# A change to a kernel

A Trainium2 kernel in raw Bass. Each change is traced through the code before it is run; then its result is given, and at the end why.

## The inputs

From the reference program:

~~~python
D_MODEL = 2048
BATCH = 1
SEQ = 512
DEPTH = 1
DEC_BATCH = 8
DEC_SEQ = 4
PAST_LEN = 4096
PAGE_SIZE = 128
HEAD_DIM = 64
N_ATT_HEADS = 16
N_KV_HEADS = 4
KV_GROUP = N_ATT_HEADS // N_KV_HEADS
ATT_WIDTH = N_ATT_HEADS * HEAD_DIM
N_RWKV_HEADS = 16
RWKV_WIDTH = N_RWKV_HEADS * HEAD_DIM
MIX_WIDTH = ATT_WIDTH + RWKV_WIDTH
ROPE_DIM = HEAD_DIM // 4
ROPE_THETA = 500000.0
MOBA_BLOCK = 256
MOBA_TOPK = 3
Q_BLOCK = 64
D_DECAY_LORA = 64
D_AAA_LORA = 64
D_GATE_LORA = 160
D_FF = 5632
CONV_W = 3
LN_EPS = 1e-5
GN_EPS = 64e-5
NEG_INF = -1e30
DN_ALPHA = (2.0 * DEPTH) ** 0.25
DN_BETA = (8.0 * DEPTH) ** -0.25
K_OFF = ATT_WIDTH
V_OFF = K_OFF + N_KV_HEADS * HEAD_DIM
ATT_END = V_OFF + N_KV_HEADS * HEAD_DIM
RWKV_PROJ = 3 * RWKV_WIDTH + D_DECAY_LORA + D_AAA_LORA + D_GATE_LORA
IN_WIDTH = ATT_END + RWKV_PROJ
kernel_name = "hymba_moba_rwkv7_deepnorm_convffn_step"
~~~

The reference program's inputs, by name, type and shape:

~~~text
x_prompt: float32 [1, 512, 2048]
x_sample: float32 [8, 4, 2048]
cache_k: float32 [1, 320, 128, 4, 64]
cache_v: float32 [1, 320, 128, 4, 64]
page_table: int32 [8, 32]
state_wkv: float32 [1, 8, 16, 64, 64]
state_shift: float32 [1, 8, 3360]
state_conv: float32 [1, 8, 2, 5632]
w_in: float32 [1, 2048, 4896]
w_out: float32 [1, 2048, 2048]
shift_mu: float32 [1, 3360]
w0: float32 [1, 1024]
w2: float32 [1, 64, 1024]
a0: float32 [1, 1024]
a2: float32 [1, 64, 1024]
g2: float32 [1, 160, 1024]
k_k: float32 [1, 1024]
k_a: float32 [1, 1024]
r_k: float32 [1, 1024]
gn_g: float32 [1, 1024]
gn_b: float32 [1, 1024]
ln1_g: float32 [1, 2048]
ln1_b: float32 [1, 2048]
ln2_g: float32 [1, 2048]
ln2_b: float32 [1, 2048]
w_up: float32 [1, 2048, 11264]
conv_w: float32 [1, 3, 5632]
conv_b: float32 [1, 5632]
w_down: float32 [1, 5632, 2048]
~~~

## The kernel

This version passes the check below. Parts that the changes do not touch are left out, as marked.

~~~python
import math
from contextlib import ExitStack
import numpy as np
import concourse.bass as bass
from concourse import mybir
F32 = mybir.dt.float32
I32 = mybir.dt.int32
ALU = mybir.AluOpType
ACT = mybir.ActivationFunctionType
AX = mybir.AxisListType.X
P = 128
D_MODEL = 2048
SEQ = 512
DEC_BATCH = 8
DEC_SEQ = 4
PAST_LEN = 4096
PAGE = 128
HD = 64
N_PAGES = PAST_LEN // PAGE
N_DEC = DEC_BATCH * DEC_SEQ
TOK = SEQ + N_DEC
HALF = TOK // 2
KT = D_MODEL // P
RW_PROJ = 3360
IN_WIDTH = 1536 + RW_PROJ
ATT_TILES = 12
IN_TILES = 39
RW_TILES = IN_TILES - ATT_TILES
LAST_W = IN_WIDTH - (IN_TILES - 1) * P
D_FF = 5632
FT = D_FF // P
SLOTS = 4
DOWN_K = FT // SLOTS
LN_EPS = 1e-5
GN_EPS = 64e-5
NEG = -1e30
ALPHA = 2.0 ** 0.25
DECAY_SCALE = -math.exp(-0.5)
CHUNK = 64
N_CHUNK = SEQ // CHUNK
PAIRS = 8
SCALE = HD ** -0.5
CONST_PARTS = [("ident", 128), ("swap", 128), ("rot", 128), ("headsum", 128), ("ones", 128),
               ("low8", 128), ("lowoff", 128), ("up8", 128), ("up", 128), ("upinc", 128),
               ("causal", 128), ("seg", 512), ("cos", TOK), ("sin", TOK), ("before", 256), ("own", 128)]
CONST_AT = {}
CONST_W = 0
# ... lines 48 to 50 left out
VEC_ROWS = [[("shift_mu", 27), ("w0", 8), ("a0", 8), ("k_k", 8), ("k_a", 8), ("r_k", 8), ("gn_g", 8), ("gn_b", 8)],
# ... lines 52 to 54 left out
VEC_AT = {}
# ... lines 56 to 58 left out
        VEC_AT[_n] = _t * P + _r
        _r += _k
def constants():
# ... lines 62 to 82 left out
    pos = np.concatenate([np.arange(SEQ), np.tile(PAST_LEN + np.arange(DEC_SEQ), DEC_BATCH)]).astype(np.float32)
# ... lines 84 to 96 left out
def hybrid_layer_kernel(nc, x_prompt, x_sample, cache_k, cache_v, page_table, state_wkv, state_shift, state_conv,
# ... lines 98 to 102 left out
    with ctx:
        def sb(name, shape, dt=F32):
            return ctx.enter_context(nc.sbuf_tensor(name, shape, dt))
        def sem(name):
            return ctx.enter_context(nc.semaphore(name))
        XT = sb("XT", [P, KT, TOK])
        W = sb("W", [P, SLOTS, KT * P])
        BIG = sb("BIG", [P, FT * TOK])
        C = sb("C", [P, CONST_W])
        VC = sb("VC", [P, 4 * P])
        ps = ctx.enter_context(nc.psum_tensor("ps", [P, 8, 512], F32))
        shiftT = sb("shiftT", [P, RW_TILES, DEC_BATCH])
        convT = sb("convT", [P, FT, 2 * DEC_BATCH])
        WORK = sb("WORK", [P, 5120])
        def const(name):
            a, n = CONST_AT[name]
            return C[:, a:a + n]
        ident = const("ident")
        ZT = BIG[:, 0:IN_TILES * TOK].rearrange("p (m t) -> p m t", t=TOK)
# ... lines 122 to 128 left out
        def carve(*shape):
            n = math.prod(shape)
            for area in free_areas:
                if area[2] - area[1] >= n:
                    area[1] += n
                    view = area[0][:, area[1] - n:area[1]]
                    if len(shape) > 1:
                        names = "abcd"[:len(shape)]
                        view = view.rearrange(f"p ({' '.join(names)}) -> p {' '.join(names)}", **dict(zip(names, shape)))
                    return view
            raise ValueError(f"no room for {shape}")
        HC = N_CHUNK // 2
        SC = 2
        D3 = BIG[:, 0:8 * TOK].rearrange("p (m t) -> p m t", t=TOK)
        LD, LC, AA, KK, SQ, PX, PY, PN, BON, G = [carve(TOK) for _ in range(10)]
        AB = AA
        LW = carve(3, P)
        AR = carve(HC, 2, P)
        BB, KB, VB = carve(HC, P), carve(HC, P), carve(HC, P)
        Nd, NdT, Lo, AKT, RKT, N4, P1T, P2T, P3T, M4T, GT, R2 = [[carve(SC, P) for _ in range(2)] for _ in range(12)]
        BR, NN, MM, M2, Bx, By, KV = [[carve(2 * SC, P) for _ in range(2)] for _ in range(7)]
        BR = [x.rearrange("p (c w) n -> p c w n", w=2) for x in BR]
        Bx = [x.rearrange("p (c w) n -> p c w n", w=2) for x in Bx]
        By = [x.rearrange("p (c w) n -> p c w n", w=2) for x in By]
        ST = [carve(P), carve(P)]
        WKV = carve(P)
        SVT = sb("SVT", [P, 6, P])
# ... lines 156 to 162 left out
        acc_free = sem("acc_free")
# ... lines 164 to 168 left out
        STEPS = {"solve_dve": ["p2", "p3", "b0", "b1", "b2", "b3", "g"], "solve_pe": ["s3", "n4", "p3", "m", "m2", "m4", "b3", "g"],
                 "solve_act": ["m", "m2", "m4"]}
        def after(name, step, n, s):
            return (n - 1 - s) * len(STEPS[name]) + 2 * STEPS[name].index(step) + s + 1
        shifted, lora_act = sem("shifted"), sem("lora_act")
# ... lines 174 to 178 left out
        S = {n: sem(n) for n in names.split()}
        names = ("sv_in state_in state_out dec_o dec_o_in rec rec_half ot_mm ot_ev "
                 "gn_mu_mm gn_sq gn_var_mm gn_root gn_ev rot_mm rope_ev rope_chain kvt_mm kvt_ev swap_mm kdup_ev qsw_ev qbd_zero qbd_ev kvt_out "
                 "stat_copy sc_mm mask_ev max_ev pexp_ev pnorm_ev pt_mm pt_ev ao_mm ao_ev att_chain "
                 "page_in kt_ev_a kt_ev_d qk_mm sc_ev soft_ev pexpd_ev ptd_mm ptd_ev pv_mm oq_ev oqt_mm of_ev osw_mm dec_ev dec_chain qb_ev gate_chain gn_chain")
# ... lines 184 to 190 left out
        dec_vecs = nc.dram_tensor("dec_vecs", (6, N_DEC, 1024), F32).ap()
        SVT6 = sb("SVT6", [P, 6 * N_DEC])
        HB = sb("HB", [P, 16])
        dec_out = nc.dram_tensor("dec_out", (N_DEC, 1024), F32).ap()
        pages = sb("pages", [1, DEC_BATCH * N_PAGES], I32)
        eps = sb("eps", [P, 2])
        SV = WORK[:, 0:1536].rearrange("p (v t j) -> p v t j", v=6, j=HD)
        SD = WORK[:, 1536:3584].rearrange("p (i j) -> p i j", j=HD)
        OD = WORK[:, 3584:3840].rearrange("p (t i) -> p t i", i=HD)
        SA = WORK[:, 3840:3872]
        E0 = IN_TILES * TOK
        TD = BIG[:, E0:E0 + 2048].rearrange("p (i j) -> p i j", j=HD)
        o_tok = BIG[0:N_DEC, E0:E0 + 1024]
        XC = WORK[:, 3872:3872 + TOK]
        XS = WORK[:, 4416:4416 + TOK]
        F0 = 20 * TOK
        RT = BIG[:, F0:F0 + TOK]
        KVT = WORK[:, 0:2560].rearrange("p (a n) -> p a n", n=512)
        QBD = WORK[:, 2560:3072].rearrange("p (r b q) -> p r b q", r=2, b=DEC_BATCH)
        QSW = WORK[:, 3072:3328].rearrange("p (f n) -> p f n", n=N_DEC)
        KDUP = BIG[:, F0:F0 + 2048].rearrange("p (v t) -> p v t", t=SEQ)
        KC = BIG[:, F0 + 2048:F0 + 2560]
        Q2 = BIG[:, F0 + 2560:F0 + 3584].rearrange("p (f t) -> p f t", t=SEQ)
        VS = BIG[:, F0 + 3584:F0 + 3840].rearrange("p (a d) -> p a d", d=HD)
        PR = [BIG[:, F0 + 3840 + 1280 * j:F0 + 5120 + 1280 * j] for j in range(2)]
        PT = [BIG[:, F0 + 6400 + 1280 * j:F0 + 7680 + 1280 * j] for j in range(2)]
        STAT = WORK[:, 3328:3392].rearrange("p (j k) -> p j k", k=4)
        W2D = W[:, :, :].rearrange("p a n -> p (a n)")
        pg = [W2D[:, 1024 * j:1024 * (j + 1)].rearrange("p (g n) -> p g n", n=256) for j in range(8)]
        SC_W = PAST_LEN + N_DEC
        SCR = BIG[:, F0:F0 + SC_W]
        KTD = [[BIG[:, F0 + 4160 + 1024 * (2 * j + b):F0 + 5184 + 1024 * (2 * j + b)].rearrange("p (r n) -> p r n", n=512)
                for b in range(2)] for j in range(2)]
        PTD = [BIG[:, F0 + 8256 + 512 * j:F0 + 8768 + 512 * j] for j in range(2)]
        PTO = BIG[:, F0 + 9280:F0 + 9408]
        OQ = BIG[:, F0 + 9408:F0 + 9536]
        OF = BIG[:, F0 + 9536:F0 + 9664]
        DS = BIG[:, F0 + 9664:F0 + 9792]
        RK = BIG[:, E0:E0 + 512].rearrange("p (c i j) -> p c i j", c=2, j=16)
        QB = BIG[:, E0 + 512:E0 + 640].rearrange("p (r b q) -> p r b q", r=2, b=2)
        ATT = BIG[:, 0:8 * TOK].rearrange("p (f t) -> p f t", t=TOK)
        HT = BIG[:, :].rearrange("p (f t) -> p f t", t=TOK)
        GPW = SEQ + 2 + DEC_BATCH * (DEC_SEQ + 2)
        GP = [WORK[:, GPW * j:GPW * (j + 1)] for j in range(2)]
        CO = [WORK[:, 2 * GPW + (GPW - 2) * j:2 * GPW + (GPW - 2) * (j + 1)] for j in range(2)]
        co_dec = [WORK[:, 2 * GPW + (GPW - 2) * j + SEQ + 2:2 * GPW + (GPW - 2) * j + SEQ + 2 + 6 * DEC_BATCH]
                  .rearrange("p (b t) -> p b t", t=DEC_SEQ + 2)[:, :, 0:DEC_SEQ] for j in range(2)]
        CVN = WORK[:, 2244:2244 + FT * 18].rearrange("p (f n) -> p f n", n=18)
        LQ = [WORK[:, 3040 + TOK * j:3040 + TOK * (j + 1)] for j in range(2)]
        RS = WORK[:, 4128:4128 + TOK]
        Y = [BIG[:, 2048 * j:2048 * (j + 1)] for j in range(5)]
        CN = BIG[0:18, 10240:10240 + D_FF]
        ROUND_OUT = [10, 10, 10, 9]
        ROUND_UP = [r + 4 for r in ROUND_OUT]
        ROUND_DOWN = [r + 22 for r in ROUND_UP]
# ... lines 246 to 264 left out
        st_v = state_wkv[0].rearrange("b h i j -> (b h) i j")
        wst_v = wkv_sample[0].rearrange("b h i j -> (b h) i j")
        @block.sync
        def _(sp):
# ... lines 269 to 272 left out
            def load_in(tile, u, rnd, width=P):
                sp.wait_ge(w_free[u], rnd + 1)
                sp.dma_start(wt[u][:, :, 0:width], win_v[:, :, bass.ds(tile * P, width)]).then_inc(w_landed[u], 16)
# ... lines 276 to 290 left out
            SMALL = 19
# ... lines 292 to 301 left out
            RWS = 9
            with sp.Fori(0, PAIRS) as p:
# ... lines 304 to 308 left out
                sp.wait_ge(S["sv_ev"], p + 1)
                sp.dma_start(dec_vecs[:, :, cols].rearrange("v t n -> t v n"), SVT[0:N_DEC]).then_inc(S["sv_out"], 16)
                sp.wait_ge(S["wkv_ev"], p + 1)
                for e in range(2):
                    sp.dma_start(wkv_prompt[0, 0, bass.ds(p * 2 + e, 1)].rearrange("h i j -> (h i) j"),
                                 WKV[e * 64:e * 64 + 64, e * 64:e * 64 + 64]).then_inc(stored, 16)
            sp.dma_start(pages[0:1, :], page_table.rearrange("(o b) n -> o (b n)", o=1)).then_inc(S["page_in"], 16)
            sp.wait_ge(S["pair_pool"], PAIRS + 1)
            for i in range(3):
                for u in range(SLOTS):
                    load_in(i * SLOTS + u, u, (7 if u < 3 else 6) + i)
                if i == 0:
                    sp.wait_ge(S["sv_out"], 16 * PAIRS + 16)
                    for v in range(6):
                        for b in range(DEC_BATCH):
                            sp.dma_start(SV[b * 16:b * 16 + 16, v], dec_vecs[v, b * DEC_SEQ:(b + 1) * DEC_SEQ].rearrange("t (h j) -> h t j", j=HD)).then_inc(S["sv_in"], 16)
                    sp.dma_start(SD, st_v[:, 0:32]).then_inc(S["state_in"], 16)
            sp.wait_ge(S["rec_half"], 1)
            sp.dma_start(wst_v[:, 0:32], SD).then_inc(S["state_out"], 16)
            sp.wait_ge(S["state_out"], 16)
            sp.dma_start(SD, st_v[:, 32:64]).then_inc(S["state_in"], 16)
            sp.wait_ge(S["rec_half"], 2)
            sp.dma_start(wst_v[:, 32:64], SD).then_inc(S["state_out"], 16)
            for b in range(DEC_BATCH):
                sp.dma_start(dec_out[b * DEC_SEQ:(b + 1) * DEC_SEQ].rearrange("t (h i) -> h t i", i=HD), OD[b * 16:b * 16 + 16]).then_inc(S["dec_o"], 16)
            sp.wait_ge(S["dec_o"], 16 * DEC_BATCH)
            sp.dma_start(o_tok, dec_out).then_inc(S["dec_o_in"], 16)
# ... lines 336 to 344 left out
            def load(u, rnd, src):
                sp.wait_ge(w_free[u], rnd + 1)
                sp.dma_start(wt[u][:, 0:src.shape[1], :], src).then_inc(w_landed[u], 16)
# ... lines 348 to 370 left out
        def _(pe):
# ... lines 372 to 398 left out
            def dense(u, rnd, n, acc, width=P):
                pe.wait_ge(w_landed[u], (rnd + 1) * 16)
                pe.wait_ge(acc_free, n + 1)
                for k in range(KT):
                    for h in range(2):
                        last = nc.tensor.matmul(ps[0:width, 2 * acc + h, 0:HALF], wt[u][:, k, 0:width],
                                                XT[:, k, h * HALF:(h + 1) * HALF], start=k == 0, stop=k == KT - 1)
                last.then_inc(w_free[u], 1)
# ... lines 407 to 426 left out
            BOTH = range(2)
            with pe.Fori(0, PAIRS) as p:
# ... lines 429 to 453 left out
                for h in BOTH:
# ... lines 455 to 478 left out
                    def products(s, items):
                        for c in range(SC):
                            for bank, at, width, lhsT, rhs in items:
                                last = nc.tensor.matmul(ps[:, bank, at + c * width:at + (c + 1) * width], lhsT(c), rhs(c), start=True, stop=True)
                        last.then_inc(S["solve_pe"], 1)
# ... lines 484 to 528 left out
                    for s in BOTH:
                        n = 4 * p + 2 * h + s + 1
                        pe.wait_ge(S["solve_dve"], after("solve_dve", "g", n, s))
                        for c in range(SC):
# ... lines 533 to 544 left out
                            old = ST[g % 2]
                            nc.tensor.matmul(state, GT[s][:, c], old, start=False, stop=True).then_inc(S["chain_mm"], 1)
                            nc.tensor.matmul(out, old, R2[s][:, c], start=False, stop=True).then_inc(S["o_mm"], 1)
                pe.wait_ge(S["o_ev"], 8 * p + 8)
                pe.wait_ge(S["chain_ev"], 8 * p + 9)
                nc.tensor.transpose(ps[:, 0, 0:P], ST[0], ident).then_inc(S["wkv_mm"], 1)
            pe.wait_ge(S["pair_pool"], PAIRS + 1)
            pe.wait_ge(acc_free, RW_TILES + 2)
            for i in range(3):
                for u in range(SLOTS):
                    dense(u, (7 if u < 3 else 6) + i, RW_TILES + 4 * i + u, u % 2)
            for u in range(8):
                pe.sem_inc(page_free[u], 1)
            pe.wait_ge(S["dec_o_in"], 16)
            for f in range(8):
                last = nc.tensor.transpose(ps[:, 4, f * N_DEC:(f + 1) * N_DEC], o_tok[:, f * P:(f + 1) * P], ident[0:N_DEC, 0:N_DEC])
            last.then_inc(S["ot_mm"], 1)
            pe.wait_ge(S["ot_ev"], 1)
            pe.wait_ge(acc_free, RW_TILES + ATT_TILES + 2)
            with pe.Fori(0, PAIRS) as p:
                pe.wait_ge(S["gn_ev"], p + 1)
                for h in BOTH:
                    last = nc.tensor.matmul(ps[:, h, 0:HALF], headsum, ZT[:, bass.ds(ATT_TILES + p, 1), h * HALF:(h + 1) * HALF].rearrange("p a t -> p (a t)"), start=True, stop=True)
                last.then_inc(S["gn_mu_mm"], 1)
                pe.wait_ge(S["gn_sq"], p + 1)
                for h in BOTH:
                    last = nc.tensor.matmul(ps[:, 2 + h, 0:HALF], headsum, XS[:, h * HALF:(h + 1) * HALF], start=True, stop=True)
                last.then_inc(S["gn_var_mm"], 1)
            for m in range(10):
                b0 = 4 + 2 * (m % 2)
                if m >= 2:
                    pe.wait_ge(S["rope_ev"], m - 1)
                for h in BOTH:
                    last = nc.tensor.matmul(ps[:, b0 + h, 0:HALF], const("rot"), ZT[:, m, h * HALF:(h + 1) * HALF], start=True, stop=True)
                last.then_inc(S["rot_mm"], 1)
            pe.wait_ge(S["rope_ev"], 10)
            pe.wait_ge(S["gn_ev"], PAIRS + 1)
            for a in range(5):
                n = P if a < 4 else N_DEC
                for m in range(4):
                    last = nc.tensor.transpose(ps[0:n, a, m * P:(m + 1) * P], ZT[:, 8 + m, a * P:a * P + n], ident)
                last.then_inc(S["kvt_mm"], 1)
            for m in range(2):
                last = nc.tensor.matmul(ps[:, 5 + m, :], const("swap"), ZT[:, 8 + m, 0:SEQ], start=True, stop=True)
            last.then_inc(S["swap_mm"], 1)
            nc.tensor.matmul(ps[:, 7, 0:256], const("swap"), ZT[:, 0:8, SEQ:TOK], start=True, stop=True).then_inc(S["swap_mm"], 1)
            pe.wait_ge(S["kvt_ev"], 5)
            pe.wait_ge(S["kdup_ev"], 1)
# ... lines 593 to 595 left out
                def head_scores(hd):
                    f, e = divmod(hd, 2)
                    rows = slice(e * 64, e * 64 + 64)
                    pe.wait_ge(S["pexp_ev"], 4 * (4 * v + hd) + 4)
                    for i in range(4):
                        last = nc.tensor.matmul(ps[:, i, 0:(i + 1) * P], Q2[rows, f, i * P:(i + 1) * P], KC[rows, 0:(i + 1) * P], start=True, stop=True)
                        last.then_inc(S["sc_mm"], 1)
# ... lines 603 to 669 left out
                nc.tensor.transpose(ps[0:N_DEC, 6, 0:P], SCR[:, PAST_LEN:SC_W], ident).then_inc(S["ptd_mm"], 1)
                def values(c):
                    pe.wait_ge(S["ptd_ev"], 9 * bp + c + 2)
                    for b in BOTH:
                        j = (2 * c + b) % 8
                        pe.wait_ge(page_landed[j], 64 * (4 * bp + 2 + c // 4) + 64)
                        for r in BOTH:
                            o = 32 * (2 * b + r)
                            for g in range(4):
                                last = nc.tensor.matmul(ps[o:o + 32, 7, 0:P], PTD[c % 2][:, g * P + o:g * P + o + 32],
                                                        pg[j][:, g, r * P:(r + 1) * P], start=(c == 0 and g == 0), stop=False, skip_group_check=True)
                        last.then_inc(page_free[j], 1)
# ... lines 682 to 697 left out
                nc.tensor.transpose(ps[:, 0, 0:P], OQ, ident).then_inc(S["oqt_mm"], 1)
# ... lines 699 to 710 left out
            def layer_norm(which):
                for k in range(KT):
                    for h in range(2):
                        last = nc.tensor.matmul(ps[:, 4 + h, 0:HALF], const("ones"), XT[:, k, h * HALF:(h + 1) * HALF], start=k == 0, stop=k == KT - 1)
                last.then_inc(S["ln_mu_mm"], 1)
                for k in range(KT):
                    pe.wait_ge(S["ln_sq"], KT * which + k + 1)
                    for h in range(2):
                        last = nc.tensor.matmul(ps[:, 6 + h, 0:HALF], const("ones"), LQ[k % 2][:, h * HALF:(h + 1) * HALF], start=k == 0, stop=k == KT - 1)
                    last.then_inc(S["ln_var_mm"], 1)
# ... lines 721 to 723 left out
            def up_tile(u, rnd, f, b0, normed=False):
                pe.wait_ge(w_landed[u], (rnd + 1) * 16)
                pe.wait_ge(S["h_ev" if u % 2 else "gate_ev"], f + 1)
                for k in range(KT):
                    if normed:
                        pe.wait_ge(S["ln_ev"], k + 1)
                    for h in range(2):
                        last = nc.tensor.matmul(ps[:, b0 + 2 * (u % 2) + h, 0:HALF], wt[u][:, k], XT[:, k, h * HALF:(h + 1) * HALF],
                                                start=k == 0, stop=k == KT - 1)
                last.then_inc(w_free[u], 1)
# ... lines 734 to 771 left out
        def _(act):
# ... lines 773 to 776 left out
            def evac(u, rnd, tile, acc, width=P):
                act.wait_ge(w_free[u], rnd + 2)
                nc.scalar.activation(ZT[0:width, bass.ds(tile, 1), :].rearrange("p a (h t) -> p (a h) t", h=2),
                                     ps[0:width, 2 * acc:2 * acc + 2, 0:HALF], ACT.Copy).then_inc(acc_free, 1)
# ... lines 781 to 789 left out
            BOTH = range(2)
            two = lambda x: x.rearrange("p (h t) -> p h t", h=2)
            with act.Fori(0, PAIRS) as p:
# ... lines 793 to 811 left out
                for h in BOTH:
# ... lines 813 to 833 left out
                    for step, dst, bank, width in (("m", MM, 1, 512), ("m2", M2, 0, 512), ("m4", M4T, 0, 256)):
                        for s in BOTH:
                            act.wait_ge(S["solve_pe"], after("solve_pe", step, 4 * p + 2 * h + s + 1, s))
                            nc.scalar.activation(dst[s], ps[:, 3 * s + bank, 0:width].rearrange("p (c n) -> p c n", n=P), ACT.Copy).then_inc(S["solve_act"], 1)
                    for x in range(HC):
# ... lines 839 to 848 left out
            for i in range(3):
                for u in range(SLOTS):
                    evac(u, (7 if u < 3 else 6) + i, 4 * i + u, u % 2)
            with act.Fori(0, PAIRS) as p:
                act.wait_ge(S["gn_mu_mm"], p + 1)
                act.wait_ge(S["gn_chain"], 4 * p + 1)
                nc.scalar.activation(XS, XC, ACT.Square).then_inc(S["gn_sq"], 1)
                act.wait_ge(S["gn_var_mm"], p + 1)
                nc.scalar.activation(two(XS), ps[:, 2:4, 0:HALF], ACT.Sqrt, bias=eps[:, 0:1], scale=1.0 / HD).then_inc(S["gn_root"], 1)
# ... lines 858 to 865 left out
            with act.Fori(0, 4) as v:
                def exps(hd):
                    act.wait_ge(S["max_ev"], 4 * v + hd + 1)
                    for i in range(4):
                        off = i * (i + 1) // 2 * P
                        nc.scalar.activation(PR[hd % 2][:, off:off + (i + 1) * P], ps[:, i, 0:(i + 1) * P], ACT.Exp,
                                             bias=STAT[:, 4 + hd % 2, i:i + 1], scale=SCALE, accum_out=STAT[:, 6 + hd % 2, i:i + 1]).then_inc(S["pexp_ev"], 1)
                exps(0)
                for hd in range(4):
# ... lines 875 to 881 left out
            act.sem_inc(S["sc_ev"], 4)
            with act.Fori(0, 4) as bp:
                def score_copy(c):
                    n = 8 * bp + c
                    act.wait_ge(S["qk_mm"], 9 * bp + c + 1)
                    for k in BOTH:
                        nc.scalar.activation(SCR[:, (2 * c + k) * 256:(2 * c + k + 1) * 256], ps[:, 4 + c % 2, k * 256:(k + 1) * 256], ACT.Copy,
                                             accum_out=DS[:, 2 * c + k:2 * c + k + 1]).then_inc(S["sc_ev"], 1)
# ... lines 890 to 910 left out
            def layer_norm(which):
                for k in range(KT):
                    act.wait_ge(S["ln_sub"], KT * which + k + 1)
                    if k >= 2:
                        act.wait_ge(S["ln_var_mm"], KT * which + k - 1)
                    nc.scalar.activation(LQ[k % 2], XT[:, k, :], ACT.Square).then_inc(S["ln_sq"], 1)
                act.wait_ge(S["ln_var_mm"], KT * which + KT)
                nc.scalar.activation(two(RS), ps[:, 6:8, 0:HALF], ACT.Sqrt, bias=eps[:, 1:2], scale=1.0 / D_MODEL).then_inc(S["ln_root"], 1)
                for k in range(KT):
                    g, b = (VC[:, VEC_AT[f"ln{which + 1}_{x}"] + k:VEC_AT[f"ln{which + 1}_{x}"] + k + 1] for x in "gb")
                    act.wait_ge(S["ln_scaled"], KT * which + k + 1)
                    nc.scalar.activation(XT[:, k, :], XT[:, k, :], ACT.Identity, scale=g, bias=b).then_inc(S["ln_ev"], 1)
# ... lines 923 to 945 left out
        def _(dve):
# ... lines 947 to 963 left out
            def link(ins):
                link_n[0] += 1
                ins.then_inc(shift_chain, 1)
                dve.wait_ge(shift_chain, link_n[0])
# ... lines 968 to 990 left out
            K = 9
            BOTH = range(2)
# ... lines 993 to 998 left out
                def link(ins):
                    count[0] += 1
                    ins.then_inc(S["rw_chain"], 1)
                    dve.wait_ge(S["rw_chain"], K * p + count[0])
# ... lines 1003 to 1103 left out
            rc = [0]
            def step(ins):
                rc[0] += 1
                ins.then_inc(S["rec"], 1)
                dve.wait_ge(S["rec"], rc[0])
            cols = lambda x, n: x.rearrange("p (a j) -> p a j", a=1).to_broadcast([P, n, HD])
            rows_of = lambda x: x.rearrange("p (i a) -> p i a", a=1).to_broadcast([P, 32, HD])
            nc.vector.memset(eps[:, 0:1], GN_EPS)
            nc.vector.memset(eps[:, 1:2], LN_EPS).then_inc(S["rec"], 1)
            rc[0] += 1
            dve.wait_ge(S["sv_in"], 16 * 6 * DEC_BATCH)
            for half in range(2):
                dve.wait_ge(S["state_in"], 16 * half + 16)
                for t in range(DEC_SEQ):
                    r, k, v, kk, ab, w = (SV[:, j, t] for j in range(6))
                    step(nc.vector.tensor_tensor(TD, SD, cols(kk, 32), ALU.mult))
                    nc.vector.tensor_reduce(SA, TD, AX, ALU.add).then_inc(S["rec"], 1)
                    rc[0] += 1
                    step(nc.vector.tensor_tensor(SD, SD, cols(w, 32), ALU.mult))
                    step(nc.vector.tensor_tensor(TD, rows_of(SA), cols(ab, 32), ALU.mult))
                    step(nc.vector.tensor_tensor(SD, SD, TD, ALU.subtract))
                    step(nc.vector.tensor_tensor(TD, rows_of(v[:, half * 32:half * 32 + 32]), cols(k, 32), ALU.mult))
                    step(nc.vector.tensor_tensor(SD, SD, TD, ALU.add))
                    step(nc.vector.tensor_tensor(TD, SD, cols(r, 32), ALU.mult))
                    step(nc.vector.tensor_reduce(OD[:, t, half * 32:half * 32 + 32], TD, AX, ALU.add))
                dve.sem_inc(S["rec_half"], 1)
            dve.wait_ge(S["ot_mm"], 1)
            nc.vector.tensor_copy(ZT[:, ATT_TILES:ATT_TILES + 8, SEQ:TOK], ps[:, 4, 0:256].rearrange("p (f n) -> p f n", n=N_DEC)).then_inc(S["ot_ev"], 1)
            dve.sem_inc(S["gn_ev"], 1)
            with dve.Fori(0, PAIRS) as p:
                o, gate, bonus = (ZT[:, bass.ds(ATT_TILES + 8 * j + p, 1), :].rearrange("p a t -> p (a t)") for j in range(3))
                dve.wait_ge(S["gn_mu_mm"], p + 1)
                nc.vector.scalar_tensor_tensor(out=two(XC), in0=ps[:, 0:2, 0:HALF], scalar=-1.0 / HD, in1=two(o), op0=ALU.mult, op1=ALU.add).then_inc(S["gn_chain"], 1)
                dve.wait_ge(S["gn_root"], p + 1)
                nc.vector.reciprocal(XS, XS).then_inc(S["gn_chain"], 1)
                dve.wait_ge(S["gn_chain"], 4 * p + 2)
                nc.vector.tensor_tensor(XC, XC, XS, ALU.mult).then_inc(S["gn_chain"], 1)
                dve.wait_ge(S["gn_chain"], 4 * p + 3)
                nc.vector.tensor_scalar(XC, XC, VC[:, bass.ds(VEC_AT["gn_g"] + p, 1)], VC[:, bass.ds(VEC_AT["gn_b"] + p, 1)], ALU.mult, ALU.add).then_inc(S["gn_chain"], 1)
                dve.wait_ge(S["gn_chain"], 4 * p + 4)
                nc.vector.tensor_tensor(XC, XC, bonus, ALU.add).then_inc(S["gate_chain"], 1)
                dve.wait_ge(S["gate_chain"], p + 1)
                nc.vector.tensor_tensor(o, XC, gate, ALU.mult).then_inc(S["gn_ev"], 1)
            dve.wait_ge(S["gn_ev"], PAIRS + 1)
            for m in range(10):
                b0 = 4 + 2 * (m % 2)
                dve.wait_ge(S["rot_mm"], m + 1)
                nc.vector.tensor_tensor(two(RT), ps[:, b0:b0 + 2, 0:HALF], two(const("sin")), ALU.mult)
                nc.vector.tensor_tensor(ZT[:, m, :], ZT[:, m, :], const("cos"), ALU.mult).then_inc(S["rope_chain"], 1)
                dve.wait_ge(S["rope_chain"], m + 1)
                nc.vector.tensor_tensor(ZT[:, m, :], ZT[:, m, :], RT, ALU.add).then_inc(S["rope_ev"], 1)
                dve.wait_ge(S["rope_ev"], m + 1)
# ... lines 1156 to 1209 left out
            dve.sem_inc(S["dec_ev"], 1)
            dve.wait_ge(S["ao_ev"], 9)
            with dve.Fori(0, 4) as bp:
                if True:
                    nc.vector.tensor_copy(QB, QBD[:, :, bass.ds(2 * bp, 2), :]).then_inc(S["qb_ev"], 1)
# ... lines 1215 to 1219 left out
                    nc.vector.tensor_copy(KTD[c % 2][1], ps[:, 2:4, :]).then_inc(S["kt_ev_d"], 1)
# ... lines 1221 to 1224 left out
                KD = 8
                def link(ins):
                    dc[0] += 1
                    ins.then_inc(S["dec_chain"], 1)
                    dve.wait_ge(S["dec_chain"], KD * bp + dc[0])
# ... lines 1230 to 1243 left out
                nc.vector.tensor_scalar(DS[:, 40:41], DS[:, 39:40], -SCALE, None, ALU.mult).then_inc(S["soft_ev"], 1)
# ... lines 1245 to 1247 left out
                nc.vector.tensor_scalar(OQ, ps[:, 7, 0:P], DS[:, 42:43], None, ALU.mult).then_inc(S["oq_ev"], 1)
# ... lines 1249 to 1269 left out
            def layer_norm(which):
                dve.wait_ge(S["ln_mu_mm"], which + 1)
                for k in range(KT):
                    nc.vector.scalar_tensor_tensor(out=two(XT[:, k, :]), in0=ps[:, 4:6, 0:HALF], scalar=-1.0 / D_MODEL, in1=two(XT[:, k, :]),
                                                   op0=ALU.mult, op1=ALU.add).then_inc(S["ln_sub"], 1)
                dve.wait_ge(S["ln_root"], which + 1)
                nc.vector.reciprocal(RS, RS).then_inc(S["ln_rs"], 1)
                dve.wait_ge(S["ln_rs"], which + 1)
                for k in range(KT):
                    nc.vector.tensor_tensor(XT[:, k, :], XT[:, k, :], RS, ALU.mult).then_inc(S["ln_scaled"], 1)
# ... lines 1280 to 1317 left out
        def _(pool):
# ... lines 1319 to 1321 left out
            BOTH = range(2)
# ... lines 1323 to 1326 left out
            with pool.Fori(0, PAIRS) as p:
                pool.wait_ge(S["exp_ev"], 4 * p + 4)
                pool.wait_ge(S["ab_ready"], p + 1)
                for h in BOTH:
# ... lines 1331 to 1338 left out
                    l.then_inc(S["bd_pool"], 1)
                pool.wait_ge(S["bd_act"], 2 * p + 2)
                pool.wait_ge(S["bonus_ev"], p + 1)
                pool.wait_ge(S["bd_pool"], 2 * p + 2)
                pool.wait_ge(S["lora_ev"], 3 * p + 3)
                pool.wait_ge(S["chain_ev"], 8 * p + 9)
                pool.wait_ge(S["wkv_ev"], p + 1)
                pool.wait_ge(S["ld_ready"], p + 2)
                pool.wait_ge(S["o_ev"], 8 * p + 8)
                for j, x in ((2, BON), (1, G)):
                    l = nc.gpsimd.tensor_copy(ZT[:, bass.ds(ATT_TILES + 8 * j + p, 1), :].rearrange("p a t -> p (a t)"), x)
                l.then_inc(S["pair_pool"], 1)
            pool.wait_ge(S["kvt_ev"], 5)
            pool.wait_ge(S["kdup_ev"], 1)
            pool.wait_ge(S["rope_ev"], 10)
            with pool.Fori(0, 4) as v:
                pool.wait_ge(S["ao_ev"], 2 * v + 1)
                nc.gpsimd.tensor_copy(KC, KDUP[:, bass.ds(v, 1)].rearrange("p a t -> p (a t)"))
                nc.gpsimd.tensor_copy(Q2, ZT[:, bass.ds(2 * v, 2), 0:SEQ])
                nc.gpsimd.tensor_copy(VS, KVT[:, 0:4, bass.ds(256 + v * HD, HD)]).then_inc(S["stat_copy"], 1)
            load_pages(pool, 1)
            pool.wait_ge(S["dec_ev"], 5)
            pool.sem_inc(S["cvn_ev"], 2)
            nc.gpsimd.memset(GP[0][:, 0:2], 0.0)
            nc.gpsimd.memset(GP[1][:, 0:2], 0.0).then_inc(S["gp_zero"], 1)
            with pool.Fori(0, FT // 2) as i:
                for j in range(2):
                    f = 2 * i + j
                    dec = GP[j][:, SEQ + 2:GPW].rearrange("p (b t) -> p b t", t=DEC_SEQ + 2)
                    pool.wait_ge(S["conv_ev"], f + 1)
                    nc.gpsimd.tensor_copy(dec[:, :, 0:2], convT[:, bass.ds(f, 1), :].rearrange("p a (b r) -> p (a b) r", r=2)).then_inc(S["gp_hist"], 1)
                    pool.wait_ge(S["gate_ev"], f + 3)
                    nc.gpsimd.tensor_copy(CVN[:, bass.ds(f, 1), 0:2].rearrange("p a n -> p (a n)"), GP[j][:, SEQ:SEQ + 2])
                    nc.gpsimd.tensor_copy(CVN[:, bass.ds(f, 1), 2:18].rearrange("p a (b r) -> p (a b) r", r=2), dec[:, :, DEC_SEQ:]).then_inc(S["cvn_ev"], 1)
_INS = ["x_prompt", "x_sample", "cache_k", "cache_v", "page_table", "state_wkv", "state_shift", "state_conv",
        "w_in", "w_out", "shift_mu", "w0", "w2", "a0", "a2", "g2", "k_k", "k_a", "r_k", "gn_g", "gn_b",
        "ln1_g", "ln1_b", "ln2_g", "ln2_b", "w_up", "conv_w", "conv_b", "w_down"]
_OUTS = [(1, SEQ, D_MODEL), (DEC_BATCH, DEC_SEQ, D_MODEL), (1, 1, SEQ, 4, HD), (1, 1, SEQ, 4, HD),
         (1, 1, 16, HD, HD), (1, 1, RW_PROJ), (1, 1, 2, D_FF), (1, DEC_BATCH, DEC_SEQ, 4, HD),
         (1, DEC_BATCH, DEC_SEQ, 4, HD), (1, DEC_BATCH, 16, HD, HD), (1, DEC_BATCH, RW_PROJ), (1, DEC_BATCH, 2, D_FF)]
def kernel(**inputs):
# ... lines 1380 to 1386 left out
    for name, a in given:
        arrays[f"in_{name}_dram"] = a
        args.append(nc.dram_tensor(f"in_{name}_dram", a.shape, _mybir.dt.from_np(a.dtype), kind="ExternalInput").ap())
    for i, shape in enumerate(_OUTS):
        args.append(nc.dram_tensor(f"out_{i}_dram", shape, F32, kind="ExternalOutput").ap())
# ... lines 1392 to 1395 left out
~~~

## The check

Each version is built for the chip and then run in the instruction-level simulator with its race detector on. The run must end, and the outputs must be finite and agree with the reference within bounds. A version can fail by a data race, a semaphore race, a deadlock, NaN or inf, wrong values, a read of memory that it has not written, or a refusal by the build. The simulator fills memory that was never written with NaN and refuses most reads of bytes that still belong to an earlier tile.

## Change 1, to the kernel above

~~~diff
--- before.py
+++ after.py
@@ -37,6 +37,8 @@
 ALPHA = 2.0 ** 0.25
 DECAY_SCALE = -math.exp(-0.5)
 CHUNK = 64
+ATT_ORDER = [8, 9, 10, 11] + list(range(8))
+ROPE_TILES = [m for m in ATT_ORDER if m not in (10, 11)]
 N_CHUNK = SEQ // CHUNK
 PAIRS = 8
 SCALE = HD ** -0.5
@@ -180,7 +182,7 @@
         names = ("sv_in state_in state_out dec_o dec_o_in rec rec_half ot_mm ot_ev "
                  "gn_mu_mm gn_sq gn_var_mm gn_root gn_ev rot_mm rope_ev rope_chain kvt_mm kvt_ev swap_mm kdup_ev qsw_ev qbd_zero qbd_ev kvt_out "
                  "stat_copy sc_mm mask_ev max_ev pexp_ev pnorm_ev pt_mm pt_ev ao_mm ao_ev att_chain "
-                 "page_in kt_ev_a kt_ev_d qk_mm sc_ev soft_ev pexpd_ev ptd_mm ptd_ev pv_mm oq_ev oqt_mm of_ev osw_mm dec_ev dec_chain qb_ev gate_chain gn_chain")
+                 "page_in kt_ev_a kt_ev_d qk_mm sc_ev soft_ev pexpd_ev ptd_mm ptd_ev pv_mm oq_ev oqt_mm of_ev osw_mm dec_ev dec_chain qb_ev gn_chain")
         S.update({n: sem(n) for n in names.split()})
         names = ("ln_mu_mm ln_sub ln_sq ln_var_mm ln_root ln_rs ln_scaled ln_ev gp_hist gp_zero gate_ev conv_chain conv_ev silu_ev h_ev "
                  "cvn_ev cn_mm cn_ev y_mm y_ev y_out")
@@ -201,10 +203,13 @@
         E0 = IN_TILES * TOK
         TD = BIG[:, E0:E0 + 2048].rearrange("p (i j) -> p i j", j=HD)
         o_tok = BIG[0:N_DEC, E0:E0 + 1024]
-        XC = WORK[:, 3872:3872 + TOK]
-        XS = WORK[:, 4416:4416 + TOK]
+        XC = [WORK[:, 3872 + SEQ * j:3872 + SEQ * (j + 1)] for j in range(2)]
+        SVF = SVT[:, :, :].rearrange("p a n -> p (a n)")
+        XS = SVF[:, 0:SEQ]
+        XC8 = WORK[:, 3872:3872 + 256]
+        XS8 = SVF[:, 0:256]
         F0 = 20 * TOK
-        RT = BIG[:, F0:F0 + TOK]
+        RT = BIG[:, E0 + 2048:E0 + 2048 + TOK]
         KVT = WORK[:, 0:2560].rearrange("p (a n) -> p a n", n=512)
         QBD = WORK[:, 2560:3072].rearrange("p (r b q) -> p r b q", r=2, b=DEC_BATCH)
         QSW = WORK[:, 3072:3328].rearrange("p (f n) -> p f n", n=N_DEC)
@@ -316,7 +321,7 @@
             sp.wait_ge(S["pair_pool"], PAIRS + 1)
             for i in range(3):
                 for u in range(SLOTS):
-                    load_in(i * SLOTS + u, u, (7 if u < 3 else 6) + i)
+                    load_in(ATT_ORDER[i * SLOTS + u], u, (7 if u < 3 else 6) + i)
                 if i == 0:
                     sp.wait_ge(S["sv_out"], 16 * PAIRS + 16)
                     for v in range(6):
@@ -550,40 +555,47 @@
                 nc.tensor.transpose(ps[:, 0, 0:P], ST[0], ident).then_inc(S["wkv_mm"], 1)
             pe.wait_ge(S["pair_pool"], PAIRS + 1)
             pe.wait_ge(acc_free, RW_TILES + 2)
-            for i in range(3):
-                for u in range(SLOTS):
-                    dense(u, (7 if u < 3 else 6) + i, RW_TILES + 4 * i + u, u % 2)
+            def rotate(r):
+                if r:
+                    pe.wait_ge(S["rope_ev"], r)
+                for h in BOTH:
+                    last = nc.tensor.matmul(ps[:, 4 + h, 0:HALF], const("rot"), ZT[:, ROPE_TILES[r], h * HALF:(h + 1) * HALF], start=True, stop=True)
+                last.then_inc(S["rot_mm"], 1)
+            for t in range(ATT_TILES):
+                u = t % SLOTS
+                dense(u, (7 if u < 3 else 6) + t // SLOTS, RW_TILES + t, u % 2)
+                if t and ATT_ORDER[t - 1] in ROPE_TILES:
+                    pe.wait_ge(acc_free, RW_TILES + t + 2)
+                    rotate(ROPE_TILES.index(ATT_ORDER[t - 1]))
+                if 1 <= t <= PAIRS:
+                    pe.wait_ge(S["gn_sq"], t)
+                    if t > 1:
+                        pe.wait_ge(S["gn_root"], 2 * t - 3)
+                    nc.tensor.matmul(ps[:, 7, :], headsum, XS, start=True, stop=True).then_inc(S["gn_var_mm"], 1)
+                if t < PAIRS:
+                    nc.tensor.matmul(ps[:, 6, :], headsum, ZT[:, ATT_TILES + t, 0:SEQ], start=True, stop=True).then_inc(S["gn_mu_mm"], 1)
             for u in range(8):
                 pe.sem_inc(page_free[u], 1)
+            pe.wait_ge(acc_free, RW_TILES + ATT_TILES + 2)
+            rotate(len(ROPE_TILES) - 1)
             pe.wait_ge(S["dec_o_in"], 16)
+            pe.wait_ge(S["rope_ev"], 10)
             for f in range(8):
                 last = nc.tensor.transpose(ps[:, 4, f * N_DEC:(f + 1) * N_DEC], o_tok[:, f * P:(f + 1) * P], ident[0:N_DEC, 0:N_DEC])
             last.then_inc(S["ot_mm"], 1)
             pe.wait_ge(S["ot_ev"], 1)
-            pe.wait_ge(acc_free, RW_TILES + ATT_TILES + 2)
-            with pe.Fori(0, PAIRS) as p:
-                pe.wait_ge(S["gn_ev"], p + 1)
-                for h in BOTH:
-                    last = nc.tensor.matmul(ps[:, h, 0:HALF], headsum, ZT[:, bass.ds(ATT_TILES + p, 1), h * HALF:(h + 1) * HALF].rearrange("p a t -> p (a t)"), start=True, stop=True)
-                last.then_inc(S["gn_mu_mm"], 1)
-                pe.wait_ge(S["gn_sq"], p + 1)
-                for h in BOTH:
-                    last = nc.tensor.matmul(ps[:, 2 + h, 0:HALF], headsum, XS[:, h * HALF:(h + 1) * HALF], start=True, stop=True)
-                last.then_inc(S["gn_var_mm"], 1)
-            for m in range(10):
-                b0 = 4 + 2 * (m % 2)
-                if m >= 2:
-                    pe.wait_ge(S["rope_ev"], m - 1)
-                for h in BOTH:
-                    last = nc.tensor.matmul(ps[:, b0 + h, 0:HALF], const("rot"), ZT[:, m, h * HALF:(h + 1) * HALF], start=True, stop=True)
-                last.then_inc(S["rot_mm"], 1)
-            pe.wait_ge(S["rope_ev"], 10)
-            pe.wait_ge(S["gn_ev"], PAIRS + 1)
+            nc.tensor.matmul(ps[:, 6, 0:256], headsum, ZT[:, ATT_TILES:ATT_TILES + 8, SEQ:TOK], start=True, stop=True).then_inc(S["gn_mu_mm"], 1)
             for a in range(5):
                 n = P if a < 4 else N_DEC
+                if a == 4:
+                    pe.wait_ge(S["ot_ev"], 1)
                 for m in range(4):
                     last = nc.tensor.transpose(ps[0:n, a, m * P:(m + 1) * P], ZT[:, 8 + m, a * P:a * P + n], ident)
                 last.then_inc(S["kvt_mm"], 1)
+            pe.wait_ge(S["gn_sq"], PAIRS + 1)
+            nc.tensor.matmul(ps[:, 7, 0:256], headsum, XS8, start=True, stop=True).then_inc(S["gn_var_mm"], 1)
+            pe.wait_ge(S["gn_root"], 2 * PAIRS + 1)
+            pe.wait_ge(S["gn_chain"], 4 * PAIRS + 1)
             for m in range(2):
                 last = nc.tensor.matmul(ps[:, 5 + m, :], const("swap"), ZT[:, 8 + m, 0:SEQ], start=True, stop=True)
             last.then_inc(S["swap_mm"], 1)
@@ -846,15 +858,25 @@
                 act.wait_ge(S["wkv_mm"], p + 1)
                 act.wait_ge(stored, 9 * 16 + 32 * p)
                 nc.scalar.activation(WKV, ps[:, 0, 0:P], ACT.Copy).then_inc(S["wkv_ev"], 1)
+            def group_norm(t):
+                if 1 <= t <= PAIRS:
+                    act.wait_ge(S["gn_var_mm"], t)
+                    nc.scalar.activation(XS, ps[:, 7, :], ACT.Ln, bias=eps[:, 0:1], scale=1.0 / HD).then_inc(S["gn_root"], 1)
+                    act.wait_ge(S["gn_root"], 2 * t - 1)
+                    nc.scalar.activation(XS, XS, ACT.Exp, scale=-0.5).then_inc(S["gn_root"], 1)
+                if t < PAIRS:
+                    act.wait_ge(S["gn_chain"], 4 * t + 1)
+                    nc.scalar.activation(XS, XC[t % 2], ACT.Square).then_inc(S["gn_sq"], 1)
             for i in range(3):
                 for u in range(SLOTS):
-                    evac(u, (7 if u < 3 else 6) + i, 4 * i + u, u % 2)
-            with act.Fori(0, PAIRS) as p:
-                act.wait_ge(S["gn_mu_mm"], p + 1)
-                act.wait_ge(S["gn_chain"], 4 * p + 1)
-                nc.scalar.activation(XS, XC, ACT.Square).then_inc(S["gn_sq"], 1)
-                act.wait_ge(S["gn_var_mm"], p + 1)
-                nc.scalar.activation(two(XS), ps[:, 2:4, 0:HALF], ACT.Sqrt, bias=eps[:, 0:1], scale=1.0 / HD).then_inc(S["gn_root"], 1)
+                    evac(u, (7 if u < 3 else 6) + i, ATT_ORDER[4 * i + u], u % 2)
+                    group_norm(4 * i + u)
+            act.wait_ge(S["gn_chain"], 4 * PAIRS + 1)
+            nc.scalar.activation(XS8, XC8, ACT.Square).then_inc(S["gn_sq"], 1)
+            act.wait_ge(S["gn_var_mm"], PAIRS + 1)
+            nc.scalar.activation(XS8, ps[:, 7, 0:256], ACT.Ln, bias=eps[:, 0:1], scale=1.0 / HD).then_inc(S["gn_root"], 1)
+            act.wait_ge(S["gn_root"], 2 * PAIRS + 1)
+            nc.scalar.activation(XS8, XS8, ACT.Exp, scale=-0.5).then_inc(S["gn_root"], 1)
             for a in range(5):
                 n = P if a < 4 else N_DEC
                 act.wait_ge(S["kvt_mm"], a + 1)
@@ -1111,48 +1133,77 @@
             nc.vector.memset(eps[:, 0:1], GN_EPS)
             nc.vector.memset(eps[:, 1:2], LN_EPS).then_inc(S["rec"], 1)
             rc[0] += 1
-            dve.wait_ge(S["sv_in"], 16 * 6 * DEC_BATCH)
-            for half in range(2):
-                dve.wait_ge(S["state_in"], 16 * half + 16)
-                for t in range(DEC_SEQ):
-                    r, k, v, kk, ab, w = (SV[:, j, t] for j in range(6))
-                    step(nc.vector.tensor_tensor(TD, SD, cols(kk, 32), ALU.mult))
-                    nc.vector.tensor_reduce(SA, TD, AX, ALU.add).then_inc(S["rec"], 1)
-                    rc[0] += 1
-                    step(nc.vector.tensor_tensor(SD, SD, cols(w, 32), ALU.mult))
-                    step(nc.vector.tensor_tensor(TD, rows_of(SA), cols(ab, 32), ALU.mult))
-                    step(nc.vector.tensor_tensor(SD, SD, TD, ALU.subtract))
-                    step(nc.vector.tensor_tensor(TD, rows_of(v[:, half * 32:half * 32 + 32]), cols(k, 32), ALU.mult))
-                    step(nc.vector.tensor_tensor(SD, SD, TD, ALU.add))
-                    step(nc.vector.tensor_tensor(TD, SD, cols(r, 32), ALU.mult))
-                    step(nc.vector.tensor_reduce(OD[:, t, half * 32:half * 32 + 32], TD, AX, ALU.add))
-                dve.sem_inc(S["rec_half"], 1)
+            def recurrence():
+                dve.wait_ge(S["sv_in"], 16 * 6 * DEC_BATCH)
+                for half in range(2):
+                    dve.wait_ge(S["state_in"], 16 * half + 16)
+                    for t in range(DEC_SEQ):
+                        r, k, v, kk, ab, w = (SV[:, j, t] for j in range(6))
+                        yield step(nc.vector.tensor_tensor(TD, SD, cols(kk, 32), ALU.mult))
+                        nc.vector.tensor_reduce(SA, TD, AX, ALU.add).then_inc(S["rec"], 1)
+                        rc[0] += 1
+                        yield
+                        yield step(nc.vector.tensor_tensor(SD, SD, cols(w, 32), ALU.mult))
+                        yield step(nc.vector.tensor_tensor(TD, rows_of(SA), cols(ab, 32), ALU.mult))
+                        yield step(nc.vector.tensor_tensor(SD, SD, TD, ALU.subtract))
+                        yield step(nc.vector.tensor_tensor(TD, rows_of(v[:, half * 32:half * 32 + 32]), cols(k, 32), ALU.mult))
+                        yield step(nc.vector.tensor_tensor(SD, SD, TD, ALU.add))
+                        yield step(nc.vector.tensor_tensor(TD, SD, cols(r, 32), ALU.mult))
+                        yield step(nc.vector.tensor_reduce(OD[:, t, half * 32:half * 32 + 32], TD, AX, ALU.add))
+                    dve.sem_inc(S["rec_half"], 1)
+            steps = recurrence()
+            def recur(n):
+                for _ in range(n):
+                    next(steps, None)
+            def rotate(r):
+                m = ROPE_TILES[r]
+                dve.wait_ge(S["rot_mm"], r + 1)
+                nc.vector.tensor_tensor(two(RT), ps[:, 4:6, 0:HALF], two(const("sin")), ALU.mult)
+                nc.vector.tensor_tensor(ZT[:, m, :], ZT[:, m, :], const("cos"), ALU.mult).then_inc(S["rope_chain"], 1)
+                dve.wait_ge(S["rope_chain"], r + 1)
+                nc.vector.tensor_tensor(ZT[:, m, :], ZT[:, m, :], RT, ALU.add).then_inc(S["rope_ev"], 1)
+                dve.wait_ge(S["rope_ev"], r + 1)
+            def norm_end(p):
+                o, gate, bonus = (ZT[:, ATT_TILES + 8 * j + p, 0:SEQ] for j in range(3))
+                x = XC[p % 2]
+                dve.wait_ge(S["gn_root"], 2 * p + 2)
+                nc.vector.tensor_tensor(x, x, XS, ALU.mult).then_inc(S["gn_chain"], 1)
+                dve.wait_ge(S["gn_chain"], 4 * p + 2)
+                nc.vector.tensor_scalar(x, x, VC[:, VEC_AT["gn_g"] + p:VEC_AT["gn_g"] + p + 1], VC[:, VEC_AT["gn_b"] + p:VEC_AT["gn_b"] + p + 1],
+                                        ALU.mult, ALU.add).then_inc(S["gn_chain"], 1)
+                dve.wait_ge(S["gn_chain"], 4 * p + 3)
+                nc.vector.tensor_tensor(x, x, bonus, ALU.add).then_inc(S["gn_chain"], 1)
+                dve.wait_ge(S["gn_chain"], 4 * p + 4)
+                nc.vector.tensor_tensor(o, x, gate, ALU.mult).then_inc(S["gn_ev"], 1)
+            for t in range(ATT_TILES):
+                recur(3)
+                if t and ATT_ORDER[t - 1] in ROPE_TILES:
+                    rotate(ROPE_TILES.index(ATT_ORDER[t - 1]))
+                if 1 <= t <= PAIRS:
+                    norm_end(t - 1)
+                if t < PAIRS:
+                    dve.wait_ge(S["gn_mu_mm"], t + 1)
+                    nc.vector.scalar_tensor_tensor(out=XC[t % 2], in0=ps[:, 6, :], scalar=-1.0 / HD, in1=ZT[:, ATT_TILES + t, 0:SEQ],
+                                                   op0=ALU.mult, op1=ALU.add).then_inc(S["gn_chain"], 1)
+                recur(4)
+            recur(80)
+            rotate(len(ROPE_TILES) - 1)
             dve.wait_ge(S["ot_mm"], 1)
-            nc.vector.tensor_copy(ZT[:, ATT_TILES:ATT_TILES + 8, SEQ:TOK], ps[:, 4, 0:256].rearrange("p (f n) -> p f n", n=N_DEC)).then_inc(S["ot_ev"], 1)
-            dve.sem_inc(S["gn_ev"], 1)
-            with dve.Fori(0, PAIRS) as p:
-                o, gate, bonus = (ZT[:, bass.ds(ATT_TILES + 8 * j + p, 1), :].rearrange("p a t -> p (a t)") for j in range(3))
-                dve.wait_ge(S["gn_mu_mm"], p + 1)
-                nc.vector.scalar_tensor_tensor(out=two(XC), in0=ps[:, 0:2, 0:HALF], scalar=-1.0 / HD, in1=two(o), op0=ALU.mult, op1=ALU.add).then_inc(S["gn_chain"], 1)
-                dve.wait_ge(S["gn_root"], p + 1)
-                nc.vector.reciprocal(XS, XS).then_inc(S["gn_chain"], 1)
-                dve.wait_ge(S["gn_chain"], 4 * p + 2)
-                nc.vector.tensor_tensor(XC, XC, XS, ALU.mult).then_inc(S["gn_chain"], 1)
-                dve.wait_ge(S["gn_chain"], 4 * p + 3)
-                nc.vector.tensor_scalar(XC, XC, VC[:, bass.ds(VEC_AT["gn_g"] + p, 1)], VC[:, bass.ds(VEC_AT["gn_b"] + p, 1)], ALU.mult, ALU.add).then_inc(S["gn_chain"], 1)
-                dve.wait_ge(S["gn_chain"], 4 * p + 4)
-                nc.vector.tensor_tensor(XC, XC, bonus, ALU.add).then_inc(S["gate_chain"], 1)
-                dve.wait_ge(S["gate_chain"], p + 1)
-                nc.vector.tensor_tensor(o, XC, gate, ALU.mult).then_inc(S["gn_ev"], 1)
+            o, gate, bonus = (ZT[:, ATT_TILES + 8 * j:ATT_TILES + 8 * j + 8, SEQ:TOK] for j in range(3))
+            eight = lambda x: x.rearrange("p (f n) -> p f n", n=N_DEC)
+            vec8 = lambda name: VC[:, VEC_AT[name]:VEC_AT[name] + 8].rearrange("p (f a) -> p f a", a=1).to_broadcast([P, 8, N_DEC])
+            nc.vector.tensor_copy(o, eight(ps[:, 4, 0:256])).then_inc(S["ot_ev"], 1)
+            dve.wait_ge(S["gn_mu_mm"], PAIRS + 1)
+            dve.wait_ge(S["ot_ev"], 1)
+            dve.wait_ge(S["gn_ev"], PAIRS)
+            x = eight(XC8)
+            nc.vector.scalar_tensor_tensor(out=x, in0=eight(ps[:, 6, 0:256]), scalar=-1.0 / HD, in1=o, op0=ALU.mult, op1=ALU.add).then_inc(S["gn_chain"], 1)
+            dve.wait_ge(S["gn_root"], 2 * PAIRS + 2)
+            for i, (y, op) in enumerate(((eight(XS8), ALU.mult), (vec8("gn_g"), ALU.mult), (vec8("gn_b"), ALU.add), (bonus, ALU.add))):
+                nc.vector.tensor_tensor(x, x, y, op).then_inc(S["gn_chain"], 1)
+                dve.wait_ge(S["gn_chain"], 4 * PAIRS + 2 + i)
+            nc.vector.tensor_tensor(o, x, gate, ALU.mult).then_inc(S["gn_ev"], 1)
             dve.wait_ge(S["gn_ev"], PAIRS + 1)
-            for m in range(10):
-                b0 = 4 + 2 * (m % 2)
-                dve.wait_ge(S["rot_mm"], m + 1)
-                nc.vector.tensor_tensor(two(RT), ps[:, b0:b0 + 2, 0:HALF], two(const("sin")), ALU.mult)
-                nc.vector.tensor_tensor(ZT[:, m, :], ZT[:, m, :], const("cos"), ALU.mult).then_inc(S["rope_chain"], 1)
-                dve.wait_ge(S["rope_chain"], m + 1)
-                nc.vector.tensor_tensor(ZT[:, m, :], ZT[:, m, :], RT, ALU.add).then_inc(S["rope_ev"], 1)
-                dve.wait_ge(S["rope_ev"], m + 1)
             dve.wait_ge(S["swap_mm"], 1)
             for kv in range(4):
                 m, own = divmod(kv, 2)
~~~

### Trace

1. Hunks in order.
 - Constants: `ATT_ORDER` = 8,9,10,11,0..7 and `ROPE_TILES` = 8,9,0..7 (ten entries).
 - Semaphores: `gate_chain` is dropped.
 - Views: `XC` becomes two 512-wide buffers in `WORK`. `XS` moves into `SVT`. `XC8` and `XS8` are new. `RT` moves to `BIG` at E0+2048.
 - SP: `load_in` takes tiles in `ATT_ORDER`; nothing else on that queue changes.
 - PE: dense tiles are interleaved with rotations (banks 4, 5), group-norm mean (bank 6) and variance (bank 7). A small tail norm covers the decode columns.
 - ACT: `group_norm(t)` follows each evacuation, with Ln and Exp in place of Sqrt.
 - DVE: the recurrence becomes a generator advanced by `recur(n)` between rotations and norms.

2. Accumulators. `dense` waits `acc_free >= n + 1` with n = 27 + t, and `rotate` waits 27 + t + 2. The old code waited `RW_TILES + 2` = 29 for all 27 evacuations, so the count is evacuations plus 2. At t = 1 the rotation waits 30, which is evacuation t=0, tile 8, exactly the tile it reads. At t = 11 it waits 40, evacuation t=10, tile 6. The final `rotate(9)` waits 41, tile 7. The tile indices are consistent.

3. Banks 6 and 7. Does mean t=1 overwrite bank 6 while DVE still reads t=0? PE first waits `gn_sq >= 1`. ACT gives that after `gn_chain >= 1`, DVE's increment on the bank-6 read. For bank 7, variance t=2 waits `gn_root >= 1`, the Ln that read it at t=1. A middle trip, t = 5, waits 7: the roots number 2 per trip, so 7 is the Ln of trip 4. Both banks are ordered.

4. `XS`. Does ACT's first Square overwrite `SVT` while the `dec_vecs` store reads it? ACT waits `gn_chain >= 1`. DVE gives that after `recur(3)`, whose first line waits `sv_in` for 768. SP issues those loads only after `sv_out >= 16 * PAIRS + 16`. The store has therefore landed. Later, Square at t=1 waits `gn_chain >= 5`, beyond the multiply (2) that reads `XS`; this is safe.

5. Group-norm counting. Trip p gives `gn_chain` 4p+1 (centre), 4p+2, 4p+3, 4p+4. At p = 7 the last is 32, so the tail's centre gives 33 = 4 * PAIRS + 1, and the tail loop waits 34 to 37. `gn_root` reaches 16, then 17 and 18. The counts agree.

6. Recurrence against SP. One token yields nine times: TD, the bare yield after `SA`, SD*w, TD, SD, TD, SD, TD, OD. Half 0 therefore has 4 * 9 = 36 yields. The 37th `next` runs `dve.sem_inc(S["rec_half"], 1)` and then `dve.wait_ge(S["state_in"], 16 * half + 16)` with half = 1, so 32. Where does call 37 fall? Each trip makes 3 + 4 = 7 calls, 35 by the end of t = 4. The `recur(3)` opening t = 5 makes calls 36, 37 and 38. So DVE waits for `state_in >= 32` at the head of t = 5, before `rotate(2)` and `norm_end(4)`.

7. Who brings `state_in` to 32? SP's second load, `sp.dma_start(SD, st_v[:, 32:64])`, stands after `sp.wait_ge(S["rec_half"], 1)`. That wait stands after the whole `for i in range(3)` loop of `load_in`. The last of these, i = 2, u = 3, has rnd = 8 and waits `w_free[3] >= 9`. `evac` waits `rnd + 2` for the dense of rnd, so 9 means the dense with rnd 7 on slot 3: i = 1, u = 3, which is t = 7. SP cannot reach the second state load until PE has run dense t = 7.

8. Can PE run dense t = 7 with DVE held at the head of t = 5? By then DVE has done rotations 0 and 1 (t = 1 and 2; t = 3 and 4 follow tiles 10 and 11, which do not rotate), so `rope_ev` is 2. `gn_chain` is 17.
 - PE t = 5: weights for t = 4..7 need dense 0..3, done. Dense 5 runs. `ATT_ORDER[4]` = 0, so `rotate(2)` waits `rope_ev >= 2`, met, and writes banks 4 and 5. `gn_sq >= 5` comes from ACT's Square at t = 4, which needs `gn_chain >= 17`, met. The variance and mean matmuls go out.
 - PE t = 6: dense 6 waits evacuation 4, met. `ATT_ORDER[5]` = 1, so `rotate(3)` first waits evacuation 5. ACT does that after `group_norm(4)`, so it is met. Then it waits `rope_ev >= 3`. The third `rope_ev` is DVE's `rotate(2)`, which is behind the `state_in` wait.
 - PE stands inside t = 6, so dense t = 7 is never issued.

9. Could something break the ring? The printed `state_in` increments are SP's two loads only. The count 32 is the same as in the old text, where the first half's wait took 16. ACT stands at `group_norm(5)`: it takes `gn_var_mm >= 5`, does Ln and Exp, then waits `gn_chain >= 21`, which DVE also owes. Pool has left its pair loop and waits on `kvt_ev`; it plays no part. The old DVE code ran the recurrence without owing PE anything, since rotation and norm on PE came after all twelve dense tiles. The new order puts DVE work ahead of dense 7. The ring is: DVE (`state_in`) on SP, SP (`w_free[3]`) on PE, PE (`rope_ev`) on DVE. No timing changes it, because each queue issues in program order.

10. Remaining places. `RT` at E0+2048..E0+2592 lies in the tail of `BIG` (E0 + 2720 is its end). If `WKV` was carved there, the last pair's `wkv_prompt` store reads the bytes that rotation 0 writes, with no printed wait on `stored` between. The Trainium skill's DMA page says completion is not FIFO per issuing engine. The free-area list is left out, so the overlap stays possible only. Group norm's Ln takes a non-negative mean of squares plus `GN_EPS`, so it stays finite. `XS8` and `XC8` reuse finished buffers, since the tail waits `gn_ev >= PAIRS`.

11. Weighing. The ring of steps 6 to 9 is met on every schedule, at t = 5 on DVE and t = 6 on PE. The possible `RT` overlap would come earlier, at t = 1, but hangs on unseen placement. The forecast is that the run stops making progress: a deadlock.

Verdict before the run: it deadlocks (chance of passing: 3 in 100).

### Result

The version deadlocked.

~~~text
DeadlockException: Deadlock detected!
simulate(): machine quiescent with 30 timeline(s) still parked — deadlock:
  core 0 I-2173: parked on SemWait { wait: SyncWait { sync_type: semaphore, id: 175, ant_name: Some("rope_ev"), wait_mode: sem_ge_imm, wait_value: Some(3), wait_reg: None }, receive_overhead_ns: 29 }
  core 0 I-251: parked on SemWait { wait: SyncWait { sync_type: semaphore, id: 111, ant_name: Some("w_free3"), wait_mode: sem_ge_imm, wait_value: Some(9), wait_reg: None }, receive_overhead_ns: 0 }
  core 0 I-4619: parked on SemWait { wait: SyncWait { sync_type: semaphore, id: 213, ant_name: Some("gn_chain"), wait_mode: sem_ge_imm, wait_value: Some(21), wait_reg: None }, receive_overhead_ns: 8 }
[cut]
~~~

## Trying a fix

Steps 6 to 9 found this fault. The message shows `rope_ev` at 3 (PE in `rotate(3)`), `w_free3` at 9 (SP's last `load_in`) and `gn_chain` at 21 (ACT's `group_norm(5)`). The rest is cut, the `state_in` wait of 32 included. The repair tried here lets SP exchange the state halves before that load.

~~~diff
--- before.py
+++ after.py
@@ -329,8 +329,9 @@
                             sp.dma_start(SV[b * 16:b * 16 + 16, v], dec_vecs[v, b * DEC_SEQ:(b + 1) * DEC_SEQ].rearrange("t (h j) -> h t j", j=HD)).then_inc(S["sv_in"], 16)
                     sp.dma_start(SD, st_v[:, 0:32]).then_inc(S["state_in"], 16)
-            sp.wait_ge(S["rec_half"], 1)
-            sp.dma_start(wst_v[:, 0:32], SD).then_inc(S["state_out"], 16)
-            sp.wait_ge(S["state_out"], 16)
-            sp.dma_start(SD, st_v[:, 32:64]).then_inc(S["state_in"], 16)
+                elif i == 1:
+                    sp.wait_ge(S["rec_half"], 1)
+                    sp.dma_start(wst_v[:, 0:32], SD).then_inc(S["state_out"], 16)
+                    sp.wait_ge(S["state_out"], 16)
+                    sp.dma_start(SD, st_v[:, 32:64]).then_inc(S["state_in"], 16)
             sp.wait_ge(S["rec_half"], 2)
             sp.dma_start(wst_v[:, 32:64], SD).then_inc(S["state_out"], 16)
~~~

SP exchanges the halves after loading t = 0 to 7. DVE reaches `rec_half` 1 with PE's work through t = 4 only, so no ring forms; load 8 then waits for dense 4. The second half ends at t = 10 without needing SP. No count changes. The remaining risk is a race that the deadlock hid, in work behind the parked waits. Chance of passing: 77 in 100.

The patched version passed the check.

The run confirms the forecast: the ring is gone and the check raised no race over `RT` or `XC`, though it shows nothing of where `WKV` lies; the patched version was not run on a chip. The patch cures the fault and keeps the whole interleaving. It gives up freedom on SP: loads 8 to 11 now stand behind `rec_half` 1 and `state_out` 16. The `rec_half` 2 wait needs no such move. The words "without needing SP" were too wide: DVE's t = 9 waits for PE's rotation after dense 9, so the end of the second half needs the exchange and SP's loads 8 and 9. They stand ahead of the `rec_half` 2 wait, so no ring forms. That DVE stood at `state_in` 32 follows from the code; the printed part of the message does not show that wait.

## Why change 1 failed

The rule comes from the code's order of waits: a queue issues in order, so a wait is met only if the queue that meets it can reach its increment without needing anything that stands behind the waiter. Before the change DVE ran the whole recurrence while it owed PE nothing for the twelve dense tiles, because rotation and norm came after the dense tiles on PE and after the recurrence on DVE.

A chip would hang too: the debugging page of the Trainium skill names unsatisfiable semaphore waits as a cause of hangs.

The trace in hindsight. The forecast was right, by the real cause. Steps 6 to 8 decided it, and they hold. Step 9's wait for ACT also matches the message. Step 10 left the `RT` overlap open because the free-area list is left out; the failing run got past rotations 0 and 1 with no race report, which does not show where `WKV` lies. The patched version leaves `RT` alone and passed, which shows only that its check raised no such race.

To carry over. When work on one engine's queue is interleaved with another engine's loop, find every wait inside the moved work, trace the queue that satisfies it past all waits standing in front, and check that none needs, directly or through another queue, anything that stands behind the waiting instruction.
